# Two-layer network: attention-recurrence mixer, Hyena convolution and two routed expert blocks

A Trainium2 kernel in Tile, and a series of changes to it. Each change is traced through the code, then its result is given.

The kernel keeps the activations `x` in SBUF and runs a mixer layer, a routed expert block, a Hyena convolution layer and a second routed expert block. Weights are prefetched by `emit` into ring tiles of tag `w`, with some in tag `sp` (`N8 = 8` slots) and some in extra tiles, while all matmul outputs share eight `ps` tiles in PSUM. Each `moe` call serves up to `CAP` tokens per expert in a first pass and repeats the pass under `tc.If(n_reg > 1, ...)` and `tc.For_i` when an expert overflows. `squares` gathers the sums for the following RMS norm, and `finish(norm)` then either modulates the transposed activations `xt[0]` or scales `x` and stores `out`. Tracked dependencies between tile accesses supply the semaphore waits, and `in_order` fixes the program order on chosen engines in some sections.

## The inputs

The reference program's inputs, by name, type and shape:

~~~text
x: float32 [1, 256, 1024]
c: float32 [1, 1024]
ctx: float32 [1, 256, 1024]
c_ctx: float32 [1024]
ada_w: float32 [2, 1024, 6144]
ada_b: float32 [2, 6144]
norm1_g: float32 [2, 1024]
norm2_g: float32 [2, 1024]
final_g: float32 [1024]
ev_w_in: float32 [1, 1024, 1696]
mla_q_norm_g: float32 [1, 384]
mla_kv_norm_g: float32 [1, 256]
mla_w_uq: float32 [1, 384, 768]
mla_w_ukv: float32 [1, 256, 1024]
lru_conv_w: float32 [1, 4, 512]
lru_conv_b: float32 [1, 512]
lru_w_a: float32 [1, 2, 8, 64, 64]
lru_b_a: float32 [1, 2, 512]
lru_w_x: float32 [1, 2, 8, 64, 64]
lru_b_x: float32 [1, 2, 512]
lru_lambda: float32 [1, 2, 512]
ev_w_out: float32 [1, 1024, 1024]
od_w_in: float32 [1, 1024, 3072]
hy_conv_w: float32 [1, 3, 3072]
hy_conv_b: float32 [1, 3072]
hy_w1: float32 [1, 33, 64]
hy_b1: float32 [1, 64]
hy_freq1: float32 [1, 64]
hy_w2: float32 [1, 64, 64]
hy_b2: float32 [1, 64]
hy_freq2: float32 [1, 64]
hy_w3: float32 [1, 64, 4096]
hy_decay: float32 [1, 4, 1024]
hy_skip: float32 [1, 2, 1024]
od_w_out: float32 [1, 1024, 1024]
router_w: float32 [1024, 16]
router_b: float32 [16]
moe_w1: float32 [2, 16, 1024, 512]
moe_w3: float32 [2, 16, 1024, 512]
moe_w2: float32 [2, 16, 512, 1024]
~~~

## The kernel

This version passes the check below. Parts that the changes do not touch are left out, as marked.

~~~python
import math
from contextlib import ExitStack
import numpy as np
import concourse.bass as bass
import concourse.tile as tile
from concourse import mybir
F32 = mybir.dt.float32
I32 = mybir.dt.int32
F32R = mybir.dt.float32r
BF16 = mybir.dt.bfloat16
AF = mybir.ActivationFunctionType
OP = mybir.AluOpType
PSUM = bass.MemoryType.PSUM
D = 1024
KD = 8
NT = 256
EPS = 1e-6
NH = 8
CAP = 64
NW = 9
N8 = 8
NX = (1, 3)
WHERE = "eeee" + "w" * 9 + "xxxee"
EARLY = {4: 2, 5: 1}
T4 = 8
LQ = 1
CH = 2
SQ = ''
# ... lines 29 to 31 left out
EB = 2
MAGIC = 12582912.0
PI_F = 3.141592502593994
QSCALE = 96 ** -0.5
LAG = 3
ORDER = ("", "", "", "")
UXL = 1
RC = 0
XC = (1, 0, 1, 1)
BT3 = 0
FJ = ((0, 1, 1), (0, 1, 1), (1, 0, 1), (1, 2, 3), (0, 3, 3), (2, 0, 2), (2, 1, 1), (2, 4, 1))
E2 = 2
BGA = 0
SEQ = 'u0 u1 g0 u2 g1 r0 u3 b1 b3 b2 b1 g2 b1 k0 s0 k1 b1 g3 b1 k2 r2 k3 b4 s1 h0 b2 s2 n R V k4 s3 K k5 v0 m b3 b1 b2 Q b1 v1 b1 v2 b2 h1 b3 x0 e x1 v3'
ATT = (2, 2, 2, 2, 4, 3, 1, 2, 3, 5)
OUTB = (9, 0, 6, 8)
NORM = 'AD'
FILLS = 40
PLAN = {(0, 3): "VV", (1, 2): "VV", (1, 5): "VV"}
TIN = 0
ADAP = (1, 2, 3, 5)
BGP = (0, 0, 1, 1, 1, 1)
def _two_pi_parts():
    a = math.floor(2.0 * math.pi * 2 ** 8) / 2 ** 8
    b = math.floor((2.0 * math.pi - a) * 2 ** 20) / 2 ** 20
    return a, b, float(np.float32(2.0 * math.pi - a - b))
TWO_PI = _two_pi_parts()
def _layout(items):
    off, n = {}, 0
    for name, w in items:
        off[name] = n
        n += w
    return off, n
PK, NPK = _layout([
# ... lines 66 to 68 left out
KC, NKC = _layout([
    ("ident", 128), ("tri", 128), ("selrow", 128), ("selc", 2), ("iota", CAP), ("lt", 16), ("cos", 32), ("sin", 32)])
def _pack_params(v):
    pk = np.zeros((128, NPK), np.float32)
    def cols(name, a):
        a = np.asarray(a)
        pk[:a.shape[0], PK[name]:PK[name] + a.shape[1]] = a
    def chunks(a):
        return np.asarray(a).reshape(-1, 128).T
# ... lines 78 to 97 left out
    cols("b2", np.tile(np.asarray(v["hy_b2"]).reshape(64, 1), (2, 1)))
    cols("f2", np.tile(np.asarray(v["hy_freq2"]).reshape(64, 1), (2, 1)))
# ... lines 100 to 136 left out
def build(tc, A, dbg=None, stop=None, cap=CAP):
    nc = tc.nc
    V, S, G, T = nc.vector, nc.scalar, nc.gpsimd, nc.tensor
    es = ExitStack()
    rounds = (NT + cap - 1) // cap
    def dump(name, ap):
        if dbg is not None and name in dbg:
            nc.sync.dma_start(dbg[name], ap)
    kp = es.enter_context(tc.tile_pool(name="keep", bufs=1))
    wp = es.enter_context(tc.tile_pool(name="wring", bufs=NW))
    pp = es.enter_context(tc.tile_pool(name="psum", bufs=8, space=PSUM))
    hp = es.enter_context(tc.tile_pool(name="eights", bufs=1))
    cnt = [0]
    def nm(s):
        cnt[0] += 1
        return f"{s}_{cnt[0]}"
    def ps():
        return pp.tile([128, 512], F32, tag="ps", name=nm("ps"))
    def eight(n="sp", *shape, dt=F32):
        t = hp.tile([128, 2048], dt, tag="sp", name=nm(n), bufs=N8)
        if len(shape) == 2:
            t = t.rearrange("p (a b) -> p a b", a=shape[0])
        return t
    def ring(n, **dims):
        t = wp.tile([128, 2048], F32R, tag="w", name=nm(n))
        return t.rearrange("p (" + " ".join(dims) + ") -> p " + " ".join(dims), **dims)
    order, made, emitted, used = [], {}, [0], [0]
    index, apart = {}, {}
    def plan(key, src, shape):
        if key not in index:
            index[key] = len(order)
            order.append((key, src, shape))
    def emit(n):
        for _ in range(n):
            if emitted[0] < len(order):
                key, src, shape = order[emitted[0]]
                emitted[0] += 1
                i = emitted[0] - 1
                t = apart[i]() if i in apart else wp.tile([128, 2048], F32, tag="w", name=nm("w"))
                v = t[:shape[0], :shape[1] * shape[2]].rearrange("p (k f) -> p k f", k=shape[1])
                nc.sync.dma_start(v, src)
                made[key] = v
    def get(key):
        while key not in made:
            emit(1)
        used[0] = max(used[0], index[key] + 1)
        return made[key]
    def mat(src, r0, nk, c0, nf):
        return src[r0:r0 + nk * 128, c0:c0 + nf].rearrange("(k p) f -> p k f", p=128)
    def plan_ada(l, s, halves=(0, 1)):
        for a in range(2 * halves[0], 2 * halves[-1] + 2):
            hf, kk = a % 2, a // 2
            plan(("ada", l, s, hf, kk), mat(A["ada_w"][l], kk * 512, 4, s * D + hf * 512, 512), (128, 4, 512))
# ... lines 190 to 218 left out
    def plan_moe(l, n=None):
        end = len(order) + n if n else 1 << 30
        for key, src, shape in moe_tiles(l):
            if len(order) < end:
                plan(key, src, shape)
# ... lines 224 to 258 left out
    pk = kp.tile([128, NPK], F32, name="pk")
# ... lines 260 to 264 left out
    kc = kp.tile([128, NKC], F32, name="kc")
    nc.sync.dma_start(kc, A["kc"])
    x = kp.tile([128, 2, D], F32, name="x")
# ... lines 268 to 274 left out
    ones = kp.tile([128, 128], F32, name="ones")
    warm = kp.tile([128, 1], F32, name="warm")
    V.memset(ones, 1.0)
    def pc(name, i=0, n=1, rows=128):
        return pk[:rows, PK[name] + i:PK[name] + i + n]
    def copy(i, out, in_):
        if i % 2:
            V.tensor_copy(out, in_)
        else:
            S.activation(out, in_, AF.Copy)
    cs = kp.tile([128, KD, 32], F32, name="cs")
    V.memset(cs, 0.0)
    sg = kp.tile([128, 2, KD], F32, name="sg")
# ... lines 288 to 293 left out
    modc = kp.tile([128, 12, KD], F32, name="modc")
    MI = {}
    def mc(l, kind):
        if (l, kind) not in MI:
            MI[l, kind] = len(MI)
        return modc[:, MI[l, kind], :]
# ... lines 300 to 313 left out
    def ada_row(l, s, hf, e):
        if hf == 0:
            grow[l, s] = kp.tile([128, D], F32, tag="grow", name=nm("grow"), bufs=2)
        p2 = ps()
        T.matmul(p2, ones, e, start=True, stop=True)
        S.activation(grow[l, s][:, hf * 512:hf * 512 + 512], p2, AF.Copy)
# ... lines 320 to 331 left out
    def later(l, s, use):
        todo.append((l, s, use))
# ... lines 334 to 384 left out
    def bg(n=1):
        for _ in range(n):
            ada_step()
    def bg_all():
        while ada_step():
            pass
    def rstd_of(ss, n, width, part=None, out=None):
        t = kp.tile([128, 5, 4], F32, tag="rs", name=nm("rs"), bufs=3)
# ... lines 393 to 411 left out
    def rms_rows(src, dst):
        ss = kp.tile([128, 2], F32, tag="ss2", name=nm("ss"), bufs=2)
        for t in range(2):
            S.activation(dst[:, t, :], src[:, t, :], AF.Square, accum_out=ss[:, t:t + 1])
        r = rstd_of(ss, 2, D)
        for t in range(2):
            V.tensor_scalar(dst[:, t, :], src[:, t, :], r[:, t:t + 1], None, op0=OP.mult)
    def project_out(src, weight, row, alloc, korder):
        po = [[ps() for n in range(2)] for t in range(2)]
        def mm(k, t, n):
            w = weight(k)
            parts = [(src[i], w[j]) for i, j in ((0, 0), (1, 0), (0, 1)) if i < len(src) and j < len(w)]
            for i, (a, b) in enumerate(parts):
                T.matmul(po[t][n], a[:, k, t * 128:t * 128 + 128], b[:, n * 512:n * 512 + 512],
                         start=(k == korder[0] and i == 0), stop=(k == korder[-1] and i == len(parts) - 1))
# ... lines 427 to 440 left out
    ENG = {"P": mybir.EngineType.PE, "A": mybir.EngineType.Activation, "D": mybir.EngineType.DVE,
           "G": mybir.EngineType.Pool, "S": mybir.EngineType.SP}
    manual = []
    def in_order(engines=""):
        if manual:
            manual.pop().__exit__(None, None, None)
        if engines:
            manual.append(tc.manual_schedule(engines={ENG[e] for e in engines}))
            manual[0].__enter__()
    class router:
        def __init__(self, l, alloc):
            self.l, self.alloc = l, alloc
            self.sc, self.sh, self.r, self.xT, self.p = mc(l, "sc2"), mc(l, "sh2"), {}, {}, {}
            self.ss = kp.tile([128, 4], F32, tag="ss4", name=nm("ss"))
            self.rg = kp.tile([128, 7, 2, 16], F32, tag="rg", name=nm("rg"))
            self.logit, self.s, self.sel, self.msk, self.gate, self.pos, self.tmp = (self.rg[:, i] for i in range(7))
            self.cmp = kp.tile([128, 2, 8, 16], F32, tag="cmp", name=nm("cmp"))
            self.sm = kp.tile([128, 5, 8], F32, tag="sm", name=nm("sm"))
        def weigh(self):
            rw = pc("rw", 0, 128).rearrange("p (k e) -> p k e", k=KD)
            self.rw = kp.tile([128, KD, 16], F32, tag="rws", name=nm("rws"))
# ... lines 462 to 466 left out
            self.bias = kp.tile([128, 16], F32, tag="rwb", name=nm("rwb"))
# ... lines 468 to 477 left out
        def weights(self, i):
            t, n = divmod(i, 2)
            if n == 0:
                self.p[t] = ps()
            for k in range(4):
                T.matmul(self.p[t][:, :16], self.xT[i][:, k * 128:k * 128 + 128], self.rw[:, 4 * n + k, :],
                         start=(n + k == 0), stop=(n + k == 4))
        def norm(self, t):
            V.tensor_tensor(self.ss[:, 2 * t:2 * t + 1], self.ss[:, 2 * t:2 * t + 1], self.ss[:, 2 * t + 1:2 * t + 2],
                            op=OP.add)
            self.r[t] = rstd_of(self.ss[:, 2 * t:2 * t + 1], 1, D)
        def logits(self, t):
            V.scalar_tensor_tensor(self.logit[:, t, :], self.p[t][:, :16], self.r[t], self.bias, op0=OP.mult,
                                   op1=OP.add)
        def run(self, out):
            self.weigh()
            next(out)
            for i in range(4):
                if i == 2:
                    self.norm(0)
                if i < 3:
                    next(out)
                self.enter(i)
                if i:
                    self.weights(i - 1)
                if i == 2:
                    self.logits(0)
            self.norm(1)
            self.weights(3)
            self.logits(1)
            self.y = [eight(n, 2, D, dt=F32R) for n in ("yh", "yl")]
            if CH == 0:
                self.choose()
                self.split(0)
                self.split(1)
            elif CH == 1:
                self.split(0)
                in_order("A")
                self.choose()
                self.split(1)
                in_order()
            elif CH == 2:
                self.split(0)
                in_order("AD")
                self.choose()
                self.split(1)
                in_order()
            elif CH == 3:
                in_order("A")
                self.choose()
                self.split(0)
                self.split(1)
                in_order()
# ... lines 531 to 550 left out
            def grp(v):
                return v.rearrange("p t (g e) -> p (t g) e", e=4)
# ... lines 553 to 574 left out
        def rounds(self):
# ... lines 576 to 581 left out
            self.nr = kp.tile([1, 1], I32, tag="nr", name=nm("nr"))
            V.tensor_copy(self.nr, sm[0:1, 4, 1:2])
        def gates(self):
            s, msk, gate, sm = self.s, self.msk, self.gate, self.sm
            V.tensor_tensor(gate, s, msk, op=OP.mult)
            V.tensor_reduce(sm[:, 2, 0:2], gate, axis=mybir.AxisListType.X, op=OP.add)
            V.tensor_scalar(sm[:, 2, 0:2], sm[:, 2, 0:2], 2.0, None, op0=OP.mult)
            V.reciprocal(sm[:, 3, 0:2], sm[:, 2, 0:2])
            V.tensor_tensor(gate, gate, sm[:, 3, 0:2, None].to_broadcast([128, 2, 16]), op=OP.mult)
    ndec = kp.tile([128, 32], F32, name="ndec")
    a2 = kp.tile([128, NT], F32, name="a2T")
    def sine(out, p, f, b, rows, alloc):
        t = alloc("sin", 512)
        a, k = t[0:rows, 0:NT], t[0:rows, NT:]
# ... lines 596 to 618 left out
    with ExitStack() as pa:
        ap = pa.enter_context(tc.tile_pool(name="mixer", bufs=1))
        def t4(n, *shape):
            return ap.tile([128] + list(shape), F32, tag="t4", name=nm(n), bufs=T4)
# ... lines 623 to 657 left out
        kl = ap.tile([128, 8, 8], F32, name="kl")
# ... lines 659 to 677 left out
        def ux_sum(b, hf):
            if hf == 0:
                uxp[b] = ps()
            for k in range(4 * hf, 4 * hf + 4):
                T.matmul(uxp[b], get(("wux", hf))[:, k % 4, b * 128:b * 128 + 128], hT[hf][:, k % 4, :], start=(k == 0),
                         stop=(k == KD - 1))
# ... lines 684 to 720 left out
        def gates(b):
            ub = u[:, b].rearrange("p s t -> p (s t)")
            r, g, th = (t4(n, 2, 512) for n in ("r", "g", "th"))
            if b % 2 == 0:
                lru["a2"] = ap.tile([128, 2, 2, 512], F32, tag="a2", name=nm("a2"))
# ... lines 726 to 745 left out
        def roots(b):
            a2 = lru["a2"].rearrange("p b d t -> p (b d t)")
            S.activation(a2, a2, AF.Sqrt, scale=0.25)
            for i in (b, b + 1):
                g = lru[i][1]
                V.tensor_tensor(g, g, lru[i][3], op=OP.mult)
# ... lines 752 to 759 left out
        ss = ap.tile([128, 6], F32, name="ssl")
# ... lines 761 to 770 left out
        kr = ap.tile([128, 4, 32], F32, name="kr")
        def norm_kv():
            rkv = rstd_of(ss[:, 0:4], 4, 256)
            o = t4("ckvn", 4, 256)
            for t in range(4):
                V.tensor_scalar(o[:, t, :], lat[t][:, :256], rkv[:, t:t + 1], None, op0=OP.mult)
                S.activation(kr[:, t, :], lat[t][:, 256:288], AF.Copy)
            return o
        def norm_q():
            rq = rstd_of(ss[:, 4:6], 2, 384)
            o = t4("cqn", 2, 384)
            for t in range(2):
                V.tensor_scalar(o[:, t, :], lat[4 + t][:, :384], rq[:, t:t + 1], None, op0=OP.mult)
            return o
# ... lines 785 to 800 left out
        def gelu():
            S.activation(gl, ug, AF.Square)
            V.tensor_scalar(gl, gl, 0.044715, 1.0, op0=OP.mult, op1=OP.add)
            V.tensor_tensor(gl, gl, ug, op=OP.mult)
            S.activation(gl, gl, AF.Tanh, scale=math.sqrt(2.0 / math.pi))
# ... lines 806 to 844 left out
        def key_features(h):
            p = ps()
            for t in range(4):
                T.transpose(p[0:96, t * 128:t * 128 + 128], km[t][:, h, :], ident)
            copy(h, kT[h // 4][0:96, h % 4, :], p[0:96, :])
        def query_features(h2):
            p = ps()
            for h in (2 * h2, 2 * h2 + 1):
                for t in range(2):
                    o = (h % 2) * 256 + t * 128
                    T.transpose(p[0:96, o:o + 128], qm[t][:, h, :], ident)
            copy(h2, qT[0:96, 2 * h2:2 * h2 + 2, :], p[0:96, :].rearrange("p (h t) -> p h t", h=2))
        act = {}
        def norm_kv_():
            act["ckvn"] = norm_kv()
        def norm_q_():
            act["cqn"] = norm_q()
        def rotate_keys():
            for t in range(2):
                rotate(kr[:, 2 + t:3 + t, :], t, 1)
        def features_kv():
            act["ckvT"] = by_features(act["ckvn"], 4, 2, "kvn")
        def features_q():
            act["cqT"] = by_features(act["cqn"], 2, 3, "qn")
        def values():
            act["vt"] = eight("vt").rearrange("p (t h f) -> p t h f", t=4, h=NH)
# ... lines 871 to 884 left out
        nmx = ap.tile([128, NH, 2], F32, name="nmx")
        den = ap.tile([128, 2, NH], F32, name="den")
        rden = ap.tile([128, 2, NH], F32, name="rden")
# ... lines 888 to 897 left out
        def turn(h):
            pt[h] = t4("pt", 4, NT)
            for k2 in range(2):
                p = ps()
                for kt in (2 * k2, 2 * k2 + 1):
                    for t in range(2):
                        o = (kt % 2) * 256 + t * 128
                        T.transpose(p[:, o:o + 128], pm[h][:, t, kt * 128:kt * 128 + 128], ident)
                copy(k2, pt[h][:, 2 * k2:2 * k2 + 2, :], p.rearrange("p (k t) -> p k t", k=2))
        mixed_ = {}
        def mix_values(c):
            p = ps()
            for i in range(2):
                h = 2 * c + i
                V.reciprocal(rden[:, :, h], den[:, :, h])
                for t in range(2):
                    o = t * 128 + 64 * i
# ... lines 915 to 918 left out
            V.tensor_tensor(o, p[:, :NT].rearrange("p (t h f) -> p t h f", t=2, h=2),
                            rden[:, :, 2 * c:2 * c + 2, None].to_broadcast([128, 2, 2, 64]), op=OP.mult)
        def mix_features(c):
            p = ps()
            for t in range(2):
                T.transpose(p[:, t * 128:t * 128 + 128], mixed_[c][:, t].rearrange("p h f -> p (h f)"), ident)
            S.activation(mixT[:, c, :], p[:, :NT], AF.Copy)
        for h, n in enumerate(ATT):
            if h < NH:
                scores(h)
            if h >= 2 and h % 2:
                mix_values(h // 2 - 1)
            if h >= 4 and h % 2 == 0:
                mix_features(h // 2 - 2)
            if 1 <= h <= NH:
# ... lines 934 to 941 left out
        if BGA == 0:
            bg_all()
        route0 = router(0, lambda: t4("xT", 512))
        route0.run(out)
        bg_all()
        dump("x1", x)
    def extra(nx):
        return xp[-1].tile([128, 2048], F32, tag="x", name=nm("x"), bufs=nx)
    n = NW + N8 - 3 + NX[0]
    for i in range(84):
        if i < 5 or n <= i < n + E2:
            apart[index["w1", 0, 0, 0] + i] = eight
        elif 5 <= i % n < 5 + NX[0]:
            apart[index["w1", 0, 0, 0] + i] = lambda: extra(NX[0])
    emit(5)
    w0 = ExitStack()
    if NX[0]:
        xp.append(w0.enter_context(tc.tile_pool(name="extra0", bufs=1, reuse_waits="tile")))
    emit(n - 5)
    def moe(l, route, ws, prepare, finish, filler=None, fills=((0, 0, 0),) * 8, budget=0, late=None):
        wk = ws.enter_context(tc.tile_pool(name=f"moe{l}", bufs=1, reuse_waits="tile"))
        def f2(n):
            return wk.tile([128, 512], F32, tag="f2", name=nm(n), bufs=FT2)
        in_order(ORDER[1 + 2 * l])
        steps = filler(wk, f2) if filler else iter(())
        next(steps, None)
        sc, sh, gate, (yh, yl) = route.sc, route.sh, route.gate, route.y
        left = [budget]
        def fill(n=1):
            for _ in range(min(n, left[0])):
                left[0] -= 1
                next(steps, None)
        def w2(n, dt=F32):
            return wk.tile([128, 512], dt, tag="t2", name=nm(n), bufs=WT2[l])
        place_, xe, st, gs, hid, act, po, ye, yeh = {}, {}, {}, {}, {}, {}, {}, {}, {}
        def place(d, pos):
            P = place_[d] = wk.tile([128, 2, 4, CAP], F32R, tag="P", name=nm("P"))
            for t in range(2):
                V.tensor_tensor(P[:, t], iota[:, None, :].to_broadcast([128, 4, CAP]),
                                pos[:, t, 4 * d:4 * d + 4, None].to_broadcast([128, 4, CAP]), op=OP.is_equal)
                if cap < CAP:
                    V.memset(P[:, t, :, cap:].bitcast(F32), 0.0)
        def gather(d):
            P = place_[d]
            e = xe[d] = wk.tile([128, KD, 256], F32, tag="xe", name=nm("xe"))
            for k2 in range(4):
                p = ps()
                for kk in range(2):
                    k = 2 * k2 + kk
                    for i in range(4):
                        t = i // 2
                        T.matmul(p[:, kk * 256:kk * 256 + 256], (yl if i % 2 else yh)[:, t, k * 128:k * 128 + 128],
                                 P[:, t].rearrange("p e s -> p (e s)"), start=(i == 0), stop=(i == 3))
                k = 2 * k2
                V.tensor_scalar(e[:, k, :], p[:, :256], sc[:, k:k + 1], sh[:, k:k + 1], op0=OP.mult, op1=OP.add)
                k += 1
                S.activation(e[:, k, :], p[:, 256:], AF.Identity, scale=sc[:, k:k + 1], bias=sh[:, k:k + 1])
        def slots(j):
            p = ps()
            s = st[j] = wk.tile([128, NT], F32R, tag="st", name=nm("st"), bufs=3)
            g = gs[j] = wk.tile([128, 1], F32, tag="gs", name=nm("gs"), bufs=3)
            Pj = [place_[j // 2][:, t, j % 2 * 2:j % 2 * 2 + 2].rearrange("p e s -> p (e s)").bitcast(F32) for t in range(2)]
            for t in range(2):
                T.transpose(p[:, t * 128:t * 128 + 128], Pj[t], ident)
            for t in range(2):
                T.matmul(p[:, 256:258], Pj[t], gate[:, t, 2 * j:2 * j + 2], start=(t == 0), stop=(t == 1))
            S.activation(s, p[:, :NT], AF.Copy)
            for i in range(2):
                V.tensor_copy(g[64 * i:64 * i + 64], p[64 * i:64 * i + 64, 256 + i:257 + i])
        def up(j, nme, weight):
            p = hid[j, nme] = ps()
            for k in range(KD):
                for i in range(2):
                    o = j % 2 * 128 + 64 * i
                    T.matmul(p[64 * i:64 * i + 64, :], xe[j // 2][:, k, o:o + 64], weight(nme, 2 * j + i, k),
                             start=(k == 0), stop=(k == KD - 1), tile_position=(0, 64 * i))
        def silu(j):
            th = act[j] = w2("th")
            a = S.activation(th, hid[j, "w1"], AF.Tanh, scale=0.5)
            V.scalar_tensor_tensor(th, th, 1.0, hid[j, "w1"], op0=OP.add, op1=OP.mult)
            return a
        def times(j):
            V.tensor_tensor(act[j], act[j], hid[j, "w3"], op=OP.mult)
        def turn(j):
            p = ps()
            for k in range(4):
                T.transpose(p[:, k * 128:k * 128 + 128], act[j][:, k * 128:k * 128 + 128], ident)
            at = act[j] = w2("at")
            for i in range(2):
                copy(i, at[:, 256 * i:256 * i + 256], p[:, 256 * i:256 * i + 256])
        def down(j, n, weight, ks=range(4)):
            if 0 in ks:
                po[j, n] = ps()
            p = po[j, n]
            for k in ks:
                for i in range(2):
                    o = k * 128 + 64 * i
                    T.matmul(p[64 * i:64 * i + 64, :], act[j][:, o:o + 64],
                             weight("w2", 2 * j + i, k, n), start=(k == 0), stop=(k == 3),
                             tile_position=(0, 64 * i))
        def weigh(j, n):
            e = w2("ye")
            V.scalar_tensor_tensor(e, po[j, n], gs[j], grow[l, 5][:, n * 512:n * 512 + 512], op0=OP.mult, op1=OP.mult)
            h = w2("yeh", F32R)
            S.activation(h, e, AF.Copy)
            o = w2("yel", F32R)
            V.tensor_tensor(o, e, h.bitcast(F32), op=OP.subtract)
            ye[j, n] = (h, o)
        def back(j, t, ns=(0, 1)):
            for n in ns:
                p = ps()
                for i in range(2):
                    T.matmul(p, st[j][:, t * 128:t * 128 + 128], ye[j, n][i], start=(i == 0), stop=(i == 1))
                xs = x[:, t, n * 512:n * 512 + 512]
                V.tensor_tensor(xs, xs, p, op=OP.add)
        nrm = kp.tile([128, 3, 2], F32, tag="nrm", name=nm("nrm"))
        def squares(n):
            for t in range(2):
                S.activation(w2("sq"), x[:, t, n * 512:n * 512 + 512], AF.Square, accum_out=nrm[:, n, t:t + 1])
            if n == 0:
                V.tensor_scalar(nrm[:, 0], nrm[:, 0], 1.0 / D, EPS, op0=OP.mult, op1=OP.add)
        def norm():
            for t in range(2):
                S.activation(nrm[:, 2, t:t + 1], nrm[:, 1, t:t + 1], AF.Sqrt, scale=1.0 / D, bias=nrm[:, 0, t:t + 1])
            V.reciprocal(nrm[:, 2], nrm[:, 2])
            return nrm[:, 2]
        def first(nme, e, k, n=0):
            if nme == "w2" and e >= 14:
                return get((nme, l, e, 1 + k // 2))[:, k % 2, :] if n else get((nme, l, e, 0))[:, k, :]
            nk = 2 if nme == "w2" else 4
            return get((nme, l, e, k // nk))[:, k % nk, n * 512:n * 512 + 512]
        def again(nme, e, k, n=0):
            t = wk.tile([128, 512], F32, tag="t2", name=nm("wr"), bufs=WT2[l])
            nc.sync.dma_start(t, A["moe_" + nme][l, e, k * 128:k * 128 + 128, n * 512:n * 512 + 512])
            return t
        route.count()
        place(0, route.pos)
        route.rounds()
        gather(0)
        route.gates()
        n_reg = nc.values_load(route.nr[0:1, 0:1], min_val=1, max_val=rounds,
                               skip_runtime_bounds_check_because="one plus a count of true comparisons")
        for j in range(8):
            up(j, "w1", first)
            a = silu(j)
            if j == 7:
                with tc.issue_after(a.ins):
                    S.activation(warm, ones[:, 0:1], AF.Sqrt)
            if j == 0:
                slots(0)
                slots(1)
            else:
                back(j - 1, 0)
                back(j - 1, 1)
            fill(fills[j][0])
            up(j, "w3", first)
            times(j)
            if j % 2 and j < 7:
                place(j // 2 + 1, route.pos)
                gather(j // 2 + 1)
                slots(j + 1)
                slots(j + 2)
                fill(fills[j][1] - 1)
            else:
                fill(fills[j][1])
            turn(j)
            fill(fills[j][2])
            down(j, 0, first)
            weigh(j, 0)
            if j == 7:
# ... lines 1112 to 1114 left out
                back(j, 1, (0,))
                if late:
                    late(0)
                squares(0)
                down(j, 1, first, (2, 3))
            else:
                down(j, 1, first)
            weigh(j, 1)
        back(7, 0, (1,))
        back(7, 1, (1,))
        if late:
            late(1)
        squares(1)
        emit(NW - 4 - (emitted[0] - used[0]))
        in_order()
        if prepare:
            prepare()
        with tc.If(n_reg > 1, preferred_fallthrough_block=False) as more:
            posr = route.tmp
            V.tensor_copy(posr, route.pos)
            with tc.For_i(1, n_reg) as _:
                V.tensor_scalar(posr, posr, -float(cap), None, op0=OP.add)
                for d in range(4):
                    place(d, posr)
                    gather(d)
                    for j in (2 * d, 2 * d + 1):
                        slots(j)
                        up(j, "w1", again)
                        up(j, "w3", again)
                        silu(j)
                        times(j)
                        turn(j)
                        for n in range(2):
                            down(j, n, again)
                            weigh(j, n)
                            for t in range(2):
                                back(j, t, (n,))
            for n in range(2):
                if late:
                    late(n)
                squares(n)
        finish(norm)
        in_order(ORDER[2] if l == 0 else ORDER[3])
        for _ in steps:
            pass
    def filters(wk, t2):
        nc.scalar.dma_start(dft, A["dft"].rearrange("p (i k) -> p i k", i=8))
        w3, ex, raw, sums = {}, {}, {}, {}
        def load(o, hf):
            w = w3[o, hf] = wk.tile([128, 512], F32, tag="w3", name=nm("w3"), bufs=2)
            for i in range(2):
                c = (2 * o + i) * D + hf * 512
                nc.scalar.dma_start(w[64 * i:64 * i + 64], A["hy_w3"][0][:, c:c + 512])
        def project(o, hf, b):
            p = raw[o, hf, b] = [ps(), ps()]
            e = ex[o, hf, b] = t2("e")
            for i in range(2):
                T.matmul(p[i][:, :NT], w3[o, hf][64 * i:64 * i + 64, b * 128:b * 128 + 128], a2[64 * i:64 * i + 64],
                         start=True, stop=True, tile_position=(64 * i, 0))
                j = (2 * o + i) * 8 + hf * 4 + b
                S.activation(e[:, i * NT:i * NT + NT], hc[:, 0:NT], AF.Exp, scale=ndec[:, j:j + 1])
        def normalize(o, hf, b):
            e, p, c = ex[o, hf, b], raw[o, hf, b], hf * 4 + b
            for i in range(2):
                V.tensor_tensor(e[:, i * NT:i * NT + NT], e[:, i * NT:i * NT + NT], p[i][:, :NT], op=OP.mult)
            l1 = wk.tile([128, 2], F32, tag="l1", name=nm("l1"), bufs=2)
            V.tensor_reduce(l1[:, 0:1], e, axis=mybir.AxisListType.X, op=OP.add, apply_absolute_value=True)
            V.tensor_scalar(l1[:, 0:1], l1[:, 0:1], 1e-6, None, op0=OP.add)
            V.reciprocal(l1[:, 1:2], l1[:, 0:1])
            V.tensor_scalar(e, e, l1[:, 1:2], None, op0=OP.mult)
            q = sums[o, hf, b] = t2("q").rearrange("p (i t) -> p i t", i=2)
            G.tensor_tensor(q[:, 1], e[:, :NT], e[:, NT:], op=OP.subtract)
            V.tensor_tensor(q[:, 0], e[:, :NT], e[:, NT:], op=OP.add)
            V.tensor_tensor(q[:, 0, 0:1], q[:, 0, 0:1], pc("skip", o * 8 + c), op=OP.add)
        def taps(o, hf, b):
            q = sums[o, hf, b]
            p = ps()
            for i in range(2):
                for par in range(2):
                    m = (2 * i + par) * 128
                    T.transpose(p[:, m:m + 128], q[:, i, par::2], ident)
            if b == 0:
                spec[o, hf] = eight("spec", 4, 512)
            S.activation(spec[o, hf][:, :, b * 128:b * 128 + 128].rearrange("p (r s) c -> p r s c", r=2),
                         p.rearrange("p (s r c) -> p r s c", s=2, r=2), AF.Copy)
        load(0, 0)
        yield
        todo = [(o, hf, b) for o in range(2) for hf in range(2) for b in range(4)]
        for i in range(len(todo) + 2):
            if i < len(todo):
                if i % 4 == 1 and i + 3 < len(todo):
                    load(*todo[i + 3][:2])
                project(*todo[i])
            if 1 <= i <= len(todo):
                normalize(*todo[i - 1])
            if i >= 2:
                taps(*todo[i - 2])
            yield
            if i >= 2 and i % 4 == 1:
                o, hf = todo[i - 2][:2]
                s = [spec[o, hf][:, m, :] for m in range(4)]
                yield from butterflies([s[0], s[2], s[1], s[3]], s, t2, late=i == len(todo) + 1)
    def butterflies(src, dst, t2, late=False):
        pq = {}
        for i in (0, 2):
            p, q = pq[i] = ps(), ps()
            T.matmul(q, dft[:, i + 1, :], src[i + 1], start=True, stop=True)
            T.matmul(p, dft[:, i, :], src[i], start=True, stop=True)
            if late:
                yield
            else:
                yield from shares(pq, i, dst, t2)
        if late:
            for i in (0, 2):
                yield from shares(pq, i, dst, t2)
    def shares(pq, i, dst, t2):
        p, q = pq[i]
        qs = t2("qs")
        S.activation(qs, q, AF.Copy)
        V.tensor_tensor(dst[i // 2], p, qs, op=OP.add)
        if i == 0:
            V.tensor_tensor(dst[2], p, qs, op=OP.subtract)
        else:
            V.tensor_tensor(dst[3], qs, p, op=OP.subtract)
        yield
    with w0 as ws:
        xt = []
        def turned(n):
            if not xt:
                xt.append(eight("xt", KD, NT))
            for k2 in range(2 * n, 2 * n + 2):
                p = ps()
                for i in range(2):
                    for t in range(2):
                        o, c = i * NT + t * 128, (2 * k2 + i) * 128
                        T.transpose(p[:, o:o + 128], x[:, t, c:c + 128], ident)
                copy(XC[k2], xt[0][:, 2 * k2:2 * k2 + 2, :], p.rearrange("p (k t) -> p k t", k=2))
        def prepare():
            made_[:] = [eight("v", 2, D)]
            in_order(NORM)
        def modulated(norm):
            dg = made_[0].rearrange("p a (b t) -> p (a b) t", t=NT)
            sc1, sh1 = mc(1, "sc1"), mc(1, "sh1")
            r = norm()
            p = ps()
            for t in range(2):
                o = slice(t * 128, t * 128 + 128)
                V.tensor_scalar(dg[:, 0, o], ident, r[:, t:t + 1], None, op0=OP.mult)
                T.matmul(p[:, o], ones, dg[:, 0, o], start=True, stop=True)
            rows = dg[:, 1, :]
            copy(RC, rows, p[:, :NT])
            for k2 in range(4):
                f = xt[0][:, 2 * k2:2 * k2 + 2, :]
                V.tensor_tensor(f, f, rows[:, None, :].to_broadcast([128, 2, NT]), op=OP.mult)
                for i in range(2):
                    k = 2 * k2 + i
                    if i == 0 and k2:
                        V.tensor_scalar(f[:, i], f[:, i], sc1[:, k:k + 1], sh1[:, k:k + 1], op0=OP.mult, op1=OP.add)
                    else:
                        S.activation(f[:, i], f[:, i], AF.Identity, scale=sc1[:, k:k + 1], bias=sh1[:, k:k + 1])
        made_ = []
        moe(0, route0, ws, prepare, modulated, filters, FJ, FILLS, turned)
        dump("x2", x)
        hT, y = xt[0], made_[0]
    later(1, 2, "row")
    later(1, 5, "row")
    with ExitStack() as ph:
        hk_ = ph.enter_context(tc.tile_pool(name="hyena", bufs=1, reuse_waits="tile"))
        def t2(n, *shape):
            return hk_.tile([128, 512], F32, tag="t2", name=nm(n), bufs=HT2)
        def te(n, *shape):
            return hk_.tile([128] + list(shape), F32, tag=n, name=nm(n), bufs=EB) if n == "e" else t2(n)
        ada_alloc[0] = te
        v, x1 = y, eight("x1", 2, D)
        x2 = hk_.tile([128, KD, NT], F32, name="x2")
        us, work, prod = {}, [], {}
        def do(n=1):
            for _ in range(n):
                while work and next(work[0], True):
                    work.pop(0)
        def project(n, **hooks):
            hf = n % 2
            pp_ = [ps(), ps()]
            for g in range(4):
                w = get(("odin", n, g // 2))
                for b in range(4):
                    pb = pp_[b // 2][:, (b % 2) * NT:(b % 2) * NT + NT]
                    for k in (2 * g, 2 * g + 1):
                        T.matmul(pb, w[:, k % 4, b * 128:b * 128 + 128], hT[:, k, :],
                                 start=(k == 0 and b % 2 == 0), stop=(k == KD - 1 and b % 2 == 1))
                do(2)
                bg(BGP[n])
# ... lines 1307 to 1309 left out
            for b2 in range(2):
                u2 = t2("u").rearrange("p (b t) -> p b t", b=2) if n < 4 else x2[:, hf * 4 + 2 * b2:hf * 4 + 2 * b2 + 2, :]
                us[n].append(u2)
                for b in (2 * b2, 2 * b2 + 1):
                    pb = pp_[b2][:, (b % 2) * NT:(b % 2) * NT + NT]
                    c = n * 4 + b
                    u = u2[:, b % 2, :]
                    S.activation(u, pb, AF.Identity, scale=pc("hw", 24 + c), bias=pc("hb", c))
                    V.scalar_tensor_tensor(u[:, 1:], pb[:, :NT - 1], pc("hw", c), u[:, 1:], op0=OP.mult, op1=OP.add)
                    V.scalar_tensor_tensor(u[:, :NT - 1], pb[:, 1:], pc("hw", 48 + c), u[:, :NT - 1], op0=OP.mult,
                                           op1=OP.add)
        def by_tokens(n):
            hf = n % 2
            for par in range(2):
                p = ps()
                for b in range(4):
                    T.transpose(p[:, b * 128:b * 128 + 128], us[n][b // 2][:, b % 2, par::2], ident)
                copy(0, (v if n < 2 else x1)[:, par, hf * 512:hf * 512 + 512], p)
        def conv_fwd(o, hf):
            cols = slice(hf * 512, hf * 512 + 512)
            f = [t2("f") for _ in range(4)]
            z = x1 if o else v
            for _ in butterflies([z[:, i % 2, cols] for i in range(4)], f, t2):
                pass
            work.append(products(o, hf, f))
        def products(o, hf, f):
            C, Sn, C1, S1 = f
            H = [spec[o, hf][:, i, :] for i in range(4)]
# ... lines 1338 to 1340 left out
            for step in range(3):
# ... lines 1342 to 1352 left out
                yield
            (c1, b1, s1, t1), (c0, b0, s0, t0) = out
            V.tensor_tensor(s0, c0, c1, op=OP.add)
            V.tensor_tensor(t0, b0, b1, op=OP.subtract)
            yield
            V.tensor_tensor(s1, c0, c1, op=OP.subtract)
            V.tensor_tensor(t1, b0, b1, op=OP.add)
            prod[o, hf] = ((s0, t0), (s1, t1))
        def inv_tokens(hf):
            while (0, hf) not in prod:
                do()
            sp = prod[0, hf]
            cols = slice(hf * 512, hf * 512 + 512)
            for par in range(2):
                p = ps()
# ... lines 1368 to 1370 left out
        def inv_features(hf):
# ... lines 1372 to 1374 left out
            for b2 in range(2):
                p = ps()
                for b in (2 * b2, 2 * b2 + 1):
                    for par in range(2):
                        m = (b % 2) * NT + par * 128
                        for i in range(2):
                            T.matmul(p[:, m:m + 128], sp[par][i][:, b * 128:b * 128 + 128], dft[:, 4 + 2 * i + par, :],
                                     start=(i == 0), stop=(i == 1))
                c = slice(hf * 4 + 2 * b2, hf * 4 + 2 * b2 + 2)
                xv = x2[:, c, :].rearrange("p b (t two) -> p b two t", two=2)
                V.tensor_tensor(xv, xv, p.rearrange("p (b two t) -> p b two t", b=2, two=2), op=OP.mult)
# ... lines 1386 to 1399 left out
        inv_tokens(1)
        project(5, g1=lambda: conv_fwd(1, 1), g3=lambda: inv_features(0))
        out = project_out([x2], lambda k: [get(("odo", k // 2 * 2))[:, k % 2, :]], lambda: grow[1, 2], t2,
                          tuple(range(8)))
        for k in range(4):
            if k == 3:
                inv_features(1)
            next(out)
            bg(2)
            do(2)
        dump("z2", x2)
        bg_all()
        S.activation(warm, ones[:, 0:1], AF.Tanh)
        emit(WHERE.index("x") - sum(EARLY.values()))
        route1 = router(1, lambda: t2("xT"))
        route1.run(out)
    dump("x3", x)
    xp.append(es.enter_context(tc.tile_pool(name="extra", bufs=1, reuse_waits="tile")))
    emit(len(WHERE) - WHERE.index("x"))
    with ExitStack() as ws:
        fg = []
        def final_gain():
            fg.append(wp.tile([128, 2048], F32, tag="w", name="fg")[:, :D])
            nc.sync.dma_start(fg[0], A["final_g"][None, :].to_broadcast([128, D]))
        def final(norm):
            c0, c1 = slice(0, 512), slice(512, 1024)
            for t in range(2):
                V.tensor_tensor(x[:, t, c0], x[:, t, c0], fg[0][:, c0], op=OP.mult)
            r = norm()
            for t in range(2):
                S.activation(x[:, t, c0], x[:, t, c0], AF.Copy, scale=r[:, t:t + 1])
                nc.scalar.dma_start(A["out"][0, t * 128:t * 128 + 128, c0], x[:, t, c0])
                V.scalar_tensor_tensor(x[:, t, c1], x[:, t, c1], r[:, t:t + 1], fg[0][:, c1], op0=OP.mult, op1=OP.mult)
                nc.sync.dma_start(A["out"][0, t * 128:t * 128 + 128, c1], x[:, t, c1])
        moe(1, route1, ws, final_gain, final)
    in_order()
    es.close()
_BIG = ("x", "ctx", "ada_w", "ada_b", "final_g", "ev_w_in", "mla_w_uq", "mla_w_ukv", "lru_w_a", "lru_w_x",
        "ev_w_out", "od_w_in", "hy_w3", "od_w_out", "moe_w1", "moe_w3", "moe_w2")
def arrays_of(inputs):
    v = {k: np.asarray(a) for k, a in inputs.items()}
    out = {"in_pk": _pack_params(v)}
    for name, a in zip(("kc", "hc", "dft"), _shape_constants()):
        out["in_" + name] = a
    for name in _BIG:
        out["in_" + name] = np.ascontiguousarray(v[name])
    return out
def kernel(**inputs):
    import concourse.bacc as bacc
    from concourse.bass_utils import run_bass_kernel_spmd
    nc = bacc.Bacc("TRN2", target_bir_lowering=False, num_devices=1)
    arrays = arrays_of(inputs)
    aps = {n[3:]: nc.dram_tensor(n, a.shape, mybir.dt.from_np(a.dtype), kind="ExternalInput").ap()
           for n, a in arrays.items()}
    aps["out"] = nc.dram_tensor("out_0_dram", (1, NT, D), F32, kind="ExternalOutput").ap()
    with tile.TileContext(nc, schedule_with_timeline_sim=True) as tc:
        build(tc, aps)
    r = run_bass_kernel_spmd(nc, [arrays], core_ids=[0])
    return r.results[0]["out_0_dram"]
~~~

## The check

Each version is built for the chip and then run in the instruction-level simulator with its race detector on. The run must end, and the outputs must be finite and agree with the reference within bounds. A version can fail by a data race (a PSUM bank conflict among them), a semaphore race, a deadlock, NaN or inf, wrong values, a read of memory that it has not written, or a refusal by the build. The simulator fills memory that was never written with NaN and refuses most reads of bytes that still belong to an earlier tile. Tile gives a tile its slot at its first write; tiles of one tag take their slots in the order in which the code first writes them, while other ready work may be reordered; a deadlock over slots is found when the kernel is built.

## Change 1, to the kernel above

~~~diff
--- before.py
+++ after.py
@@ -1129,7 +1129,9 @@
         in_order()
         if prepare:
             prepare()
-        with tc.If(n_reg > 1, preferred_fallthrough_block=False) as more:
+        with tc.If(n_reg < 2) as one:
+            finish(norm)
+        with one.Else():
             posr = route.tmp
             V.tensor_copy(posr, route.pos)
             with tc.For_i(1, n_reg) as _:
~~~

The change tests `n_reg < 2` instead, calls `finish(norm)` in that block, and moves the extra rounds into its `Else`, while the later `finish(norm)` line stays. Two things are to be checked: whether `made_[0]`, first written in one branch, keeps one valid slot for all later accesses, and whether each path scales `xt[0]` and `x` exactly once.

`prepare` calls `eight("v", 2, D)` before the conditional, but the slot is taken at the first write. That write is `V.tensor_scalar(dg[:, 0, o], ...)` in `modulated`, now inside `tc.If(n_reg < 2)`. Tag `sp` has `N8 = 8` slots. Four `spec` tiles and `xt` hold five of them, the five that `n = NW + N8 - 3 + NX[0]` first lends to weights. The three it leaves out are `yh`, `yl` and one standing tile, which makes 8 of 8.

`spec` and `xt` have readers in the Hyena phase. `yh` and `yl` have their last reader in `gather(d)`, which is in the `Else` of this same conditional. The conditional therefore needs a slot for `v` before it starts, while the only slots due to come free are released after it. That circle stops the build.

On counts, `n_reg` of 1 would call `finish` in the branch and again at the later line, scaling `xt[0]` and `x` twice. Above 1 it would run once. This second fault would show only in a run, which the deadlock precludes.

Verdict: it deadlocks.

Result: the version deadlocked.

~~~text
DeadlockException: Deadlock detected!
Tile w_1377_5561 (needed by I-5562, InstDMACopy from kernel.py::177) is waiting for a slot of tag 'w' of pool 'wring' (bufs=9); all of that tag's slots are held by w_1352_5444, w_1353_5446, w_1361_5499, w_1376_5559, w_745_3427, w_746_3429, w_747_3431, w_748_3433, w_749_3435.
Tile v_750_3437 (needed by I-3440, BassTileConditionalBlock from kernel.py::1132) is waiting for a slot of tag 'sp' of pool 'eights' (bufs=8); all of that tag's slots are held by fixed_2_71, spec_408_2092, spec_510_2508, spec_571_2740, spec_665_3119, xt_729_3371, yh_316_1648, yl_317_1649.
If the tiles on a line above must be live at the same time, raise bufs= for their tag or give some of them another tag.
  line 1457, in kernel: with tile.TileContext(nc, schedule_with_timeline_sim=True) as tc:
~~~

## Change 2, to the kernel above

~~~diff
--- before.py
+++ after.py
@@ -1251,7 +1251,6 @@
                 copy(XC[k2], xt[0][:, 2 * k2:2 * k2 + 2, :], p.rearrange("p (k t) -> p k t", k=2))
         def prepare():
             made_[:] = [eight("v", 2, D)]
-            in_order(NORM)
         def modulated(norm):
             dg = made_[0].rearrange("p a (b t) -> p (a b) t", t=NT)
             sc1, sh1 = mc(1, "sc1"), mc(1, "sh1")
~~~

The change removes `in_order(NORM)` from `prepare`, so the Activation and DVE instructions from there through `finish` are no longer under a manual schedule. Two things are to be checked: whether tracked dependencies alone order the accesses to `nrm`, `made_[0]` and `xt[0]` around the conditional block, and whether the `sp` and `ps` tiles still obtain slots without a deadlock in the scheduler's order.

`squares` writes `nrm[:, 0]` and `nrm[:, 1]` before the block and again inside it. `norm` reads both into `nrm[:, 2]`, `V.reciprocal` rewrites that, and `V.tensor_scalar(dg[:, 0, o], ...)` reads it. `xt[0]` is written by `turned` before and inside the block, then by `modulated`. All of these are accesses to pool tiles, so each carries a tracked dependency, with the block as one unit among them. The Trainium skill's VectorE page states that issue order alone does not make a same-engine read after write safe, so the waits already came from that tracking.

The first write of `made_[0]` reads `nrm[:, 2]` and so follows the block. There `yh` and `yl` have had their last read, in `gather`, and return two of the eight `sp` slots. `modulated` takes one `ps` tile in code order, and the earlier ones are emptied by work such as `back` and `turned`, which needs nothing later.

The next `in_order` finds `manual` empty, which `if manual:` permits. Both places hold.

Verdict: it passes the check.

Result: the version passed the check.

## Change 3, on top of change 2

~~~diff
--- before.py
+++ after.py
@@ -1153,7 +1153,9 @@
                 if late:
                     late(n)
                 squares(n)
-        finish(norm)
+            finish(norm)
+        with more.Else():
+            finish(norm)
         in_order(ORDER[2] if l == 0 else ORDER[3])
         for _ in steps:
             pass
~~~

The change replaces the single `finish(norm)` after the conditional with one call at the end of the `tc.If` block and one in `more.Else()`. Two things are to be checked: whether each path runs `finish` exactly once, after its last `squares(1)`, and whether `made_[0]`, allocated before the branches and first written inside them, has one valid slot in both and afterwards.

With `n_reg` above 1 the block runs its rounds, then `late(n)` and `squares(n)` for both halves, then `finish(norm)`. With `n_reg` of 1 the `Else` runs `finish(norm)` after the `squares(1)` that stands before the conditional. Each path thus calls it once, on final sums, and the first place holds.

`made_[0]` comes from `eight("v", 2, D)` in `prepare` and takes its `sp` slot at its first write, `V.tensor_scalar(dg[:, 0, o], ...)`. Both such writes now lie inside the conditional, which is scheduled as a unit and needs the slot before it starts. Of the `N8 = 8` slots, four hold `spec`, one holds `xt`, two hold `yh` and `yl`, and one holds the standing tile that completes the 3 in `n = NW + N8 - 3 + NX[0]`.

None of the eight can come free first. `products` and `project` read `spec` and `hT` after the conditional, and `gather(d)` reads `yh` and `yl` inside it. The conditional waits for `v`, `v` waits for `yh` or `yl`, and those wait for the conditional: the build deadlocks.

Verdict: it deadlocks.

Result: the version deadlocked.

~~~text
DeadlockException: Deadlock detected!
Tile w_1377_5558 (needed by I-5559, InstDMACopy from kernel.py::177) is waiting for a slot of tag 'w' of pool 'wring' (bufs=9); all of that tag's slots are held by w_1352_5441, w_1353_5443, w_1361_5496, w_1376_5556, w_745_3427, w_746_3429, w_747_3431, w_748_3433, w_749_3435.
Tile v_750_3437 (needed by I-3438, BassTileConditionalBlock from kernel.py::1132) is waiting for a slot of tag 'sp' of pool 'eights' (bufs=8); all of that tag's slots are held by fixed_2_71, spec_408_2092, spec_510_2508, spec_571_2740, spec_665_3119, xt_729_3371, yh_316_1648, yl_317_1649.
If the tiles on a line above must be live at the same time, raise bufs= for their tag or give some of them another tag.
  line 1456, in kernel: with tile.TileContext(nc, schedule_with_timeline_sim=True) as tc:
~~~

## Change 4, to the kernel above

~~~diff
--- before.py
+++ after.py
@@ -1057,14 +1057,14 @@
         nrm = kp.tile([128, 3, 2], F32, tag="nrm", name=nm("nrm"))
         def squares(n):
             for t in range(2):
-                S.activation(w2("sq"), x[:, t, n * 512:n * 512 + 512], AF.Square, accum_out=nrm[:, n, t:t + 1])
+                sq = S.activation(w2("sq"), x[:, t, n * 512:n * 512 + 512], AF.Square, accum_out=nrm[:, n, t:t + 1])
             if n == 0:
                 V.tensor_scalar(nrm[:, 0], nrm[:, 0], 1.0 / D, EPS, op0=OP.mult, op1=OP.add)
-        def norm():
-            for t in range(2):
-                S.activation(nrm[:, 2, t:t + 1], nrm[:, 1, t:t + 1], AF.Sqrt, scale=1.0 / D, bias=nrm[:, 0, t:t + 1])
-            V.reciprocal(nrm[:, 2], nrm[:, 2])
-            return nrm[:, 2]
+            else:
+                for t in range(2):
+                    S.activation(nrm[:, 2, t:t + 1], nrm[:, 1, t:t + 1], AF.Sqrt, scale=1.0 / D, bias=nrm[:, 0, t:t + 1])
+                V.reciprocal(nrm[:, 2], nrm[:, 2])
+            return sq.ins
         def first(nme, e, k, n=0):
             if nme == "w2" and e >= 14:
                 return get((nme, l, e, 1 + k // 2))[:, k % 2, :] if n else get((nme, l, e, 0))[:, k, :]
@@ -1153,7 +1153,6 @@
                 if late:
                     late(n)
                 squares(n)
-        finish(norm)
         in_order(ORDER[2] if l == 0 else ORDER[3])
         for _ in steps:
             pass
~~~

The change moves the Sqrt and reciprocal from `norm` into `squares(1)`, makes `squares` return an instruction, and deletes `norm` and the `finish(norm)` call. Two things are to be checked: whether `nrm[:, 2]` is computed from the final sums of both halves on either path of the conditional, and whether `xt[0]` is still modulated and `out` still written.

`squares(0)` fills `nrm[:, 0]` and scales it before `squares(1)` is called, both in the first pass and in the block's `for n in range(2)` loop. `squares(1)` fills `nrm[:, 1]`, then takes the Sqrt with `nrm[:, 0]` as bias and the reciprocal into `nrm[:, 2]`. If the block runs, both halves are summed again and `nrm[:, 2]` is rewritten, so it holds the final value on either path.

`finish` remains a parameter of `moe`, but the deleted line was its only call. In layer 0 `modulated` never runs, so `hT = xt[0]` carries the transposed `x` without norm or modulation. Those values are wrong but finite, and `made_[0]` is later filled by `by_tokens`.

In layer 1 `final` never runs. The only two DMAs to `A["out"]` are in `final`, one on `nc.scalar` and one on `nc.sync` per `t`. No instruction stores any of the 256 × 1024 elements, so the output tensor keeps the NaN fill of unwritten memory. This hides the layer 0 error.

Verdict: it produces NaN or inf.

Result: the version produced NaN or inf.

~~~text
output 0 (1, 256, 1024): relative error nan (under 2e-2 is asked for); farthest at (0, 0, 0): nan for 2.7793781757354736; 262144 of 262144 elements are not finite
~~~
